# A change to a kernel

A Trainium2 kernel in raw Bass. Each change is traced through the code before it is run; then its result is given, and at the end why.

## The inputs

From the reference program:

~~~python
D_MODEL = 1024
BATCH = 1
SEQ = 1024
DEPTH = 1
DEC_BATCH = 1
DEC_SEQ = 64
PAST_LEN = 2048
CHUNK = 64
Q_BLOCK = 128
MIX_WIDTH = D_MODEL
DIFF_WIDTH = MIX_WIDTH // 2
SB_WIDTH = MIX_WIDTH - DIFF_WIDTH
DIFF_HEADS = 4
DIFF_QK_DIM = 64
DIFF_V_DIM = DIFF_WIDTH // DIFF_HEADS
DIFF_QK_WIDTH = DIFF_HEADS * 2 * DIFF_QK_DIM
SB_HEADS = 8
SB_HEAD_DIM = SB_WIDTH // SB_HEADS
IN_WIDTH = 2 * DIFF_QK_WIDTH + DIFF_WIDTH + 3 * SB_WIDTH
D_FF = -(-8 * D_MODEL // (3 * 256)) * 256
RMS_EPS = 1e-6
NEG_INF = -1e30
kernel_name = 'hymba_diff_stickbreak_stream_step'
_drawn_inputs = setup_inputs
def setup_inputs(seed: int = 0) -> dict:
    key = jax.random.key(seed)
    ks = jax.random.split(key, 20)
    f32 = jnp.float32
    nrm = lambda k, shape, scale: jax.random.normal(k, shape, f32) * scale
    return {
        'x_prompt': nrm(ks[0], (BATCH, SEQ, D_MODEL), 1.0),
        'x_sample': nrm(ks[1], (DEC_BATCH, DEC_SEQ, D_MODEL), 1.0),
        'cache_diff_k': nrm(ks[2], (DEPTH, DEC_BATCH, PAST_LEN, DIFF_HEADS, 2 * DIFF_QK_DIM), 1.0),
        'cache_diff_v': nrm(ks[3], (DEPTH, DEC_BATCH, PAST_LEN, DIFF_HEADS, DIFF_V_DIM), 1.0),
        'cache_sb_k': nrm(ks[4], (DEPTH, DEC_BATCH, PAST_LEN, SB_HEADS, SB_HEAD_DIM), 1.0),
        'cache_sb_v': nrm(ks[5], (DEPTH, DEC_BATCH, PAST_LEN, SB_HEADS, SB_HEAD_DIM), 1.0),
        'norm_attn_g': 1.0 + nrm(ks[6], (DEPTH, D_MODEL), 0.02),
        'w_in': nrm(ks[7], (DEPTH, D_MODEL, IN_WIDTH), D_MODEL ** -0.5),
        'lambda_q1': nrm(ks[8], (DEPTH, DIFF_QK_DIM), 0.1),
        'lambda_k1': nrm(ks[9], (DEPTH, DIFF_QK_DIM), 0.1),
        'lambda_q2': nrm(ks[10], (DEPTH, DIFF_QK_DIM), 0.1),
        'lambda_k2': nrm(ks[11], (DEPTH, DIFF_QK_DIM), 0.1),
        'diff_subln_g': 1.0 + nrm(ks[12], (DEPTH, DIFF_V_DIM), 0.02),
        'w_out': nrm(ks[13], (DEPTH, MIX_WIDTH, D_MODEL), MIX_WIDTH ** -0.5),
        'norm_ffn_g': 1.0 + nrm(ks[14], (DEPTH, D_MODEL), 0.02),
        'w_gate': nrm(ks[15], (DEPTH, D_MODEL, D_FF), D_MODEL ** -0.5),
        'w_up': nrm(ks[16], (DEPTH, D_MODEL, D_FF), D_MODEL ** -0.5),
        'w_down': nrm(ks[17], (DEPTH, D_FF, D_MODEL), D_FF ** -0.5),
        'norm_final_g': 1.0 + nrm(ks[18], (D_MODEL,), 0.02),
    }
def setup_inputs(seed=0):
    import zlib
    import numpy as np
    out = dict(_drawn_inputs(seed))
    spreads = {}
    factors = {'norm_attn_g': 2.734,
     'lambda_k1': 8.0,
     'lambda_q2': 8.0,
     'diff_subln_g': 6.046,
     'norm_ffn_g': 4.566,
     'norm_final_g': 8.402,
     'cache_diff_k': 8.0,
     'cache_diff_v': 8.0}
    for name, (base, spread) in spreads.items():
        noise = np.random.default_rng([zlib.crc32(name.encode()), seed]).standard_normal(out[name].shape)
        drawn = base * np.exp(spread * noise) if base else spread * noise
        out[name] = __import__('jax').numpy.asarray(drawn.astype(out[name].dtype))
    for name, factor in factors.items():
        out[name] = (out[name] * factor).astype(out[name].dtype)
    return out
~~~

## The kernel

This version passes the check below. Parts that the changes do not touch are left out, as marked.

~~~python
import itertools
import math
from contextlib import ExitStack
import concourse.bass as bass
from concourse import mybir
F32 = mybir.dt.float32
F32R = mybir.dt.float32r
ALU = mybir.AluOpType
ACT = mybir.ActivationFunctionType
AX = mybir.AxisListType
P = 128
CHUNK = 64
# ... lines 13 to 15 left out
BANK = 512
# ... lines 17 to 34 left out
def project(nc, t):
    dec, seq = t["dec"], t["seq"]
# ... lines 37 to 41 left out
    HT = seq // 2
    TT = HT // P
# ... lines 44 to 46 left out
    NPROD = 7
    NG = t["w_in"].shape[1] // (2 * BANK)
    M = NPROD * NG
# ... lines 50 to 53 left out
    for _ in range(NG - 1):
# ... lines 55 to 57 left out
    later = [(side, n) for n in range(4, M) for side in "ab"]
# ... lines 59 to 61 left out
    first_unit = [("q", 0), ("q", 1), ("k", 0), ("k", 1)]
    high_order += sum(n_parts[1:], []) + ["both"] + first_parts + later + first_unit
    low_order = [("w", 0), ("w", 1)] + n_parts[0] + [("own", 2), ("own", 3)] + [("w", k) for k in range(2, KD)]
    low_order += sum(n_parts[1:], []) + ["both"] + first_parts + later + first_unit
    sum_order = ["both", ("t1", 0), ("s1", 0), ("s1", 1), ("s1", 2), ("t2", 0), ("s1", 3)]
    sum_order += [("s2", r) for r in range(TT)] + ["s3", ("t3", 0), ("t4", 0), "s4"]
    sum_order += [(kind, g) for g in range(1, NG) for kind in ("t1", "t2", "t3", "t4")]
    copy_order = [("p1", 0, r) for r in range(TT)]
    copy_order += [x for g in range(NG) for x in
                   ([("p1", g, r) for r in range(TT)] if g else []) + [("sample", 2 * g)] +
                   [("p5", g, r) for r in range(TT)] + [("sample", 2 * g + 1)]]
    high, low, sum_of, copy_of = ({what: n + 1 for n, what in enumerate(order_of)}
                                  for order_of in (high_order, low_order, sum_order, copy_order))
    with ExitStack() as ctx:
        def sbuf(name, shape, dtype=F32):
            return ctx.enter_context(nc.sbuf_tensor(name, shape, dtype))
        def psum(name, shape):
            return ctx.enter_context(nc.psum_tensor(name, shape, F32))
        def sem(name):
            return ctx.enter_context(nc.semaphore(name))
        a_raw = sbuf("a_raw", [P, 7, HK, HT])
        a11, a12, a22, s3, s1, s2, s4 = (a_raw[:, j] for j in range(7))
# ... lines 84 to 95 left out
        squares, g_sb = (s4.rearrange("p a n -> p (a n)")[:, j * D:(j + 1) * D] for j in range(2))
        out_sb = t["staging"][:, 0:TT * BANK].rearrange("p (s n) -> p s n", n=BANK)
        ps_proj = psum("ps_proj", [P, NBANK, BANK])
        ps_s = psum("ps_s", [P, 3, BANK])
        x_loaded = [t["x_first_loaded"]] + [sem(f"x_loaded{i}") for i in range(1, 3)]
        w_first_loaded = [sem(f"w_first_loaded{i}") for i in range(4)]
        w_more_loaded = [sem(f"w_more_loaded{i}") for i in range(2)]
        g_loaded = sem("g_loaded")
        squared = sem("squared")
        rstd_done = sem("rstd_done")
        normed = sem("normed")
        turned = sem("turned")
        n_raw = sem("n_raw")
        highs_done = sem("highs_done")
        lows_done = sem("lows_done")
        sums_made = sem("sums_made")
        projected = sem("projected")
        copied = sem("copied")
        added = sem("added")
        summed = sem("summed")
        steps_cleared = sem("steps_cleared")
        steps_loaded, steps_stored = t["steps_loaded"], t["steps_stored"]
        steps_made = sem("steps_made")
# ... lines 119 to 128 stand in the diff
            return x[:, j * BANK:min((j + 1) * BANK, x.shape[1])]
        first_scale = QSCALE / SLOPES[0]
        def slot(n):
            x = t["shared"][:, n % 2 * 4 * HK * BANK:(n % 2 + 1) * 4 * HK * BANK]
            return [x[:, j * HK * BANK:(j + 1) * HK * BANK].rearrange("p (k n) -> p k n", k=HK) for j in range(4)]
        def factors(n):
            g, q = divmod(n, NPROD)
            b11, b21, b12, b22, t2 = (w_raw[:, s] for s in PLACES[g])
            return ((a11, b11), (a12, b21), (s1, b11), (s2, t2), (s3, b12), (a22, b21), (s4, b22))[q]
        def landed(g, b):
            if g:
                return w_first_loaded[b], 16 * (g + 1)
            return w_more_loaded[b - 2], 16
        def result(n, r):
            return 2 * r + n if n < 2 else TT * n + r
        result_of = {result(n, r): (n, r) for n in range(M) for r in range(TT)}
        def bank(n, r):
            return ps_proj[:, result(n, r) % NBANK]
        def done(n, r):
            return result(n, r) + 1
        def adds(n, r, last=True):
            g, q = divmod(n, NPROD)
            ahead, each = {1: (0, 1), 3: (TT, 2), 4: (3 * TT, 2), 5: (5 * TT, 1), 6: (6 * TT, 1)}[q]
            return TT * NPROD * g + ahead + each * r + (each if last else 1)
# ... lines 153 to 161 left out
        @block.sync
        def _(sp):
# ... lines 164 to 169 left out
            def load_w(g, b):
                if g:
                    sp.wait_ge(lows_done, low["b", NPROD * (g - 1) + 2 + b])
# ... lines 173 to 177 left out
            def store_half(c, n, col, upper, s):
                sp.wait_ge(added, adds(n, TT - 1))
# ... lines 180 to 183 left out
            def store_sample(m):
                sp.wait_ge(summed, m + 1)
# ... lines 186 to 199 left out
            def load_first_unit():
                sp.wait_ge(lows_done, low["a", M - 1])
# ... lines 202 to 216 left out
            for g in range(NG):
                more = g + 1 < NG
# ... lines 219 to 232 left out
                if g == 0:
                    sp.wait_ge(lows_done, low["both"])
# ... lines 235 to 246 left out
        @block.gpsimd
# ... lines 248 to 274 left out
        @block.scalar
        def _(act):
# ... lines 277 to 303 left out
            def copy_5(g, r):
                act.wait_ge(projected, done(NPROD * g + 2, r))
                if g:
                    act.wait_ge(added, adds(NPROD * g - 1, r))
# ... lines 308 to 310 left out
            def store(g, upper, r):
                act.wait_ge(added, adds(NPROD * g + (5 if upper else 6), r))
# ... lines 313 to 381 left out
            for n in range(2, M):
# ... lines 383 to 388 left out
                if n == M - 1:
                    nc.scalar.preload_act_table_set("natural_log_exp_and_others")
                    act.wait_ge(g_loaded, 80 + 64)
                    wait_product(act, M - 2)
                    for what in first_unit[0:3]:
                        high_unit(what)
                    store(g, 0, 0)
                    high_unit(first_unit[3])
# ... lines 397 to 400 left out
                if n + 2 < M:
# ... lines 402 to 405 left out
                if q in (5, 6):
                    for r in range(TT - 1 if n == M - 1 else 0, TT):
                        store(g, int(q == 5), r)
        @block.vector
        def _(dve):
# ... lines 411 to 419 left out
            def low_n(p):
                t0, n = rows[p]
                for j in range(2):
# ... lines 423 to 427 left out
                    nc.vector.tensor_tensor(lo, turned_values(p, j), hi.bitcast(F32), ALU.subtract).then_inc(lows_done, 1)
            def low_first(k):
                dve.wait_ge(highs_done, high["w", k])
                _, _, hi, lo = slot(k // HK)
                nc.vector.tensor_tensor(lo[:, k % HK], w_raw[:, k // HK, k % HK], hi[:, k % HK].bitcast(F32),
                                        ALU.subtract).then_inc(lows_done, 1)
# ... lines 434 to 436 left out
            def low_both():
                dve.wait_ge(highs_done, high["both"])
                hi, lo = (s_parts[:, 2 * HK:, a:a + dec] for a in (0, dec))
                nc.vector.tensor_tensor(lo, s_raw[:, 0], hi.bitcast(F32), ALU.subtract).then_inc(lows_done, 1)
# ... lines 441 to 457 left out
            def sum_t(g, k):
                b11, b21, b12, b22, t2 = (w_raw[:, s] for s in PLACES[g])
                if k == 1:
                    dve.wait_ge(lows_done, low["b", NPROD * g] if g else low["w", HK - 1])
                    dve.wait_ge(*landed(g, 2))
                    nc.vector.tensor_tensor(b11, b12, b11, ALU.subtract).then_inc(sums_made, 1)
                elif k == 2:
                    dve.wait_ge(*landed(g, 3))
                    dve.wait_ge(sums_made, sum_of["t1", g])
                    if g:
                        dve.wait_ge(lows_done, low["b", NPROD * g - 1])
# ... lines 469 to 472 left out
                else:
                    dve.wait_ge(sums_made, sum_of["t2", g])
                    dve.wait_ge(lows_done, low["b", NPROD * g + 1] if g else low["w", KD - 1])
                    nc.vector.tensor_tensor(b21, b21, t2, ALU.subtract).then_inc(sums_made, 1)
            def low_a(n, what, cols=slice(None)):
                hi, lo, _, _ = slot(n)
                dve.wait_ge(highs_done, high[what])
                nc.vector.tensor_tensor(lo[:, :, cols], factors(n)[0][:, :, cols], hi[:, :, cols].bitcast(F32),
                                        ALU.subtract).then_inc(lows_done, 1)
            def low_b(n):
                _, _, hi, lo = slot(n)
                dve.wait_ge(highs_done, high["b", n])
                nc.vector.tensor_tensor(lo, factors(n)[1], hi.bitcast(F32), ALU.subtract).then_inc(lows_done, 1)
            def low_sum(n, r):
                low_a(n, (("s1", "s2")[n - 2], r), slice(r * P, (r + 1) * P))
            def add(n, r):
# ... lines 489 to 491 left out
                if q == 1:
# ... lines 493 to 495 left out
                    nc.vector.tensor_tensor(c11[:, r], ps, c12[:, r], ALU.add).then_inc(added, 1)
                elif q == 3:
                    dve.wait_ge(copied, copy_of["p5", g, r])
                    dve.wait_ge(added, adds(NPROD * g + 1, r))
                    nc.vector.tensor_tensor(c12[:, r], ps, c12[:, r], ALU.add).then_inc(added, 1)
                    dve.wait_ge(added, adds(n, r, False))
                    nc.vector.tensor_tensor(c22[:, r], c22[:, r], c12[:, r], ALU.add).then_inc(added, 1)
                elif q == 4:
                    dve.wait_ge(added, adds(n - 1, r))
                    if g:
                        dve.wait_ge(stored[r], 32 * g)
                    nc.vector.tensor_tensor(out_sb[:, r], ps, c12[:, r], ALU.add).then_inc(added, 1)
                    dve.wait_ge(added, adds(n, r, False))
                    nc.vector.tensor_tensor(c12[:, r], ps, c22[:, r], ALU.add).then_inc(added, 1)
                elif q == 5:
                    dve.wait_ge(added, adds(n - 1, r))
                    nc.vector.tensor_tensor(out_sb[:, r], ps, out_sb[:, r], ALU.add).then_inc(added, 1)
                else:
                    dve.wait_ge(added, adds(NPROD * g + 3, r))
                    dve.wait_ge(stored[r], 32 * g + 16)
                    nc.vector.tensor_tensor(out_sb[:, r], ps, c22[:, r], ALU.add).then_inc(added, 1)
            def low_unit(what):
# ... lines 518 to 520 left out
                if kind == "q":
# ... lines 522 to 526 left out
                    nc.vector.scalar_tensor_tensor(lo, x, first_scale, hi, ALU.mult,
                                                   ALU.subtract).then_inc(lows_done, 1)
                else:
                    nc.vector.tensor_tensor(lo, ps_s[:, 2 * j], hi, ALU.subtract).then_inc(lows_done, 1)
            def add_low_rows(m):
                dve.wait_ge(copied, copy_of["sample", m])
                nc.vector.tensor_tensor(s_out[:], sample_bank(m)[dec:2 * dec], s_out[:], ALU.add).then_inc(summed, 1)
# ... lines 534 to 538 left out
            for k in (2, 3):
                nc.vector.tensor_copy(slot(0)[2][:, k], w_raw[:, 0, k]).then_inc(lows_done, 1)
            for k in (2, 3):
                dve.wait_ge(lows_done, low["own", k])
                _, _, hi, lo = slot(0)
                nc.vector.tensor_tensor(lo[:, k], w_raw[:, 0, k], hi[:, k].bitcast(F32),
                                        ALU.subtract).then_inc(lows_done, 1)
# ... lines 546 to 588 left out
            for n in range(2, M):
                g, q = divmod(n, NPROD)
                if n == M - 1:
                    low_unit(first_unit[0])
                    low_unit(first_unit[1])
                if q not in (0, 2):
                    for r in range(TT):
                        add(n, r)
                        if n == M - 1 and r < 2:
                            low_unit(first_unit[2 + r])
                if n > 2 and q in (1, 6):
                    add_low_rows(2 * g + q // 6)
                if n + 2 < M:
# ... lines 602 to 615 left out
        @block.tensor
        def _(pe):
# ... lines 618 to 627 left out
            def turn_unit(j):
                pe.wait_ge(g_loaded, 80 + 64)
                if j:
                    pe.wait_ge(summed, 2 * (NG - 1) + 1)
# ... lines 632 to 645 left out
            def free_bank(n, r):
                if result(n, r) >= NBANK:
# ... lines 648 to 651 left out
                    else:
                        pe.wait_ge(added, adds(old, row, q != 3))
                return bank(n, r)
            def multiply_sample(n):
                g, q = divmod(n, NPROD)
                j, f, first = {0: (0, 0, True), 1: (0, 1, False), 4: (1, 0, True), 6: (1, 2, False)}[q]
                if first and g:
                    pe.wait_ge(summed, 2 * (g - 1) + j + 1)
                elif n == 0:
                    pe.wait_ge(lows_done, low["n", SAMPLE, 1])
                elif n == 4:
                    pe.wait_ge(n_raw, 2 * NT)
                elif n == 6:
                    pe.wait_ge(lows_done, low["both"])
# ... lines 666 to 680 left out
            for r in range(TT):
                for k in range(KD):
# ... lines 683 to 685 left out
                    if k % HK == 0:
                        if r == TT - 1:
                            multiply_sample(n)
                        pe.wait_ge(lows_done, low["n", r, n])
                        res = free_bank(n, r)
                    if r == 0:
                        pe.wait_ge(lows_done, low["w", k])
                    last = passes(n, r, k % HK, res, k % HK == 0)
                    if k % HK == HK - 1:
                        last.then_inc(projected, 1)
            for n in range(2, M):
                g, q = divmod(n, NPROD)
                for r in range(TT):
                    if r == TT - 1 and q in (0, 1, 4, 6):
                        multiply_sample(n)
                    if n in (2, 3):
                        pe.wait_ge(lows_done, low[("s1", "s2")[n - 2], r])
                    if r == 0:
                        pe.wait_ge(lows_done, low["b", n])
                    res = free_bank(n, r)
                    for k in range(HK):
                        if n == 2 and r == 0 and k == 2:
                            turn(8, 0)
                            turn(8, 1)
                        last = passes(n, r, k, res, k == 0)
# ... lines 711 to 716 stand in the diff
    landed = t["m_loaded"][i % 2]
    sp.dma_start(t["md"][0:n, i % 2], t["mixed"][t0:t0 + n, 0:half]).then_inc(landed, 16)
    sp.dma_start(t["ms_raw"][:, i % 2, :, 0:n],
                 t["mixedT"].rearrange("(k p) n -> p k n", p=P)[:, :, t0:t0 + n]).then_inc(landed, 16)
    if t0 == t["seq"]:
        sp.dma_start(t["m1"], t["mixed1"][t0:t0 + n, :]).then_inc(landed, 16)
def norm_heads_dve(nc, dve, t, i):
    NT = t["seq"] // P + 1
    n = P if i < NT - 1 else t["dec"]
    NH = t["mixed1"].shape[1] // P
    combined = t["combined"]
    d = t["md"][0:n, i % 2]
    dh = d.rearrange("p (h v) -> p h v", h=NH)
    squares = t["squares_m"][0:n]
    dve.wait_ge(t["m_loaded"][i % 2], 32 * (i // 2 + 1) + (16 if i == NT - 1 else 0))
    if i == NT - 1:
        nc.vector.tensor_tensor(d, t["m1"][0:n], d, ALU.add).then_inc(t["lam_combined"], 1)
        dve.wait_ge(t["lam_combined"], 1)
    if i >= 1:
        dve.wait_ge(combined, 5 * i - 3)
    nc.vector.tensor_tensor(squares, d, d, ALU.mult).then_inc(combined, 1)
    dve.wait_ge(combined, 5 * i + 1)
    nc.vector.tensor_reduce(t["head_sq"][0:n, i % 2], squares.rearrange("p (h v) -> p h v", h=NH),
# ... lines 740 to 758 left out
def attend(nc, t):
    seq, dec, past = t["seq"], t["dec"], t["past"]
    NU, ND, SPU = 8, 4, 5
    NSTEP, SB0 = NU * SPU, ND * SPU
    LIVE = past + dec
    KW = seq + LIVE
    NB = seq // P
    HALF = (NB + 1) * P
    SLOT = 2 * HALF
    VT = NB + -(-LIVE // P)
# ... lines 769 to 786 left out
    def parts(x):
        if is_sample(x):
            return [(NB, 0, LIVE)]
# ... lines 790 to 798 left out
    def blocks(x):
        if is_sample(x):
            return [(0, k // P, 0, k, min(P, LIVE - k)) for k in range(0, LIVE, P)]
# ... lines 802 to 853 left out
        for kind, table in (("prep", prep_at), ("shift", shift_at), ("wout", wout_at)):
# ... lines 855 to 865 left out
    def slot_of(e):
        return t["raw_order"][e % RAW]
    def prep_count(piece):
        return PREPS * piece[0] + piece[1] + 1 - MADE
    def turned_count(piece):
        return (PREPS - 2) * piece[0] + sum(what != "q" for what, _, _, _ in pieces[:piece[1] + 1]) - MADE // 2
    def shift_count(piece):
        return len(SHIFTED) * (piece[0] - ND) + SHIFTED.index(piece[1]) + 1
    def raw_loads(kind, piece):
        if kind == "prep":
            return 2 if pieces[piece[1]][0] == "qk" else 1
        if kind == "shift":
            where, r, _, _ = vpieces[piece[1]]
            return 2 if where == "sample" else 3 if r == 0 else 1
        return 1
    raw_landed = []
    for e, (kind, piece) in enumerate(raw_list):
        raw_landed.append((raw_landed[e - RAW] if e >= RAW else 0) + 16 * raw_loads(kind, piece))
    t["raw_final"] = {slot_of(e): raw_landed[e] for e in range(len(raw_list))}
    with ExitStack() as ctx:
        def sbuf(name, shape, dtype=F32):
            return ctx.enter_context(nc.sbuf_tensor(name, shape, dtype))
        def psum(name, shape):
# ... lines 889 to 894 stand in the diff
        qS_lo = [sbuf(f"qS_lo{b}", [P, P], F32R)[:] for b in range(2)]
        v = [sbuf(f"v{b}", [P, VT, P])[:] for b in range(2)]
        v_last = [sbuf(f"v_last{b}", [P, NB + 1])[:] for b in range(2)]
# ... lines 898 to 908 stand in the diff
        lam_rows = sbuf("lam_rows", [P, 1])
        zero_row = sbuf("zero_row", [1, P])
        ps_z = psum("ps_z", [P, RING, BANK])
        ps_aT = psum("ps_aT", [P, 2, 4, P])
        ps_o = psum("ps_o", [P, 2, BANK])
        raw_loaded = t["raw_loaded"]
        v_near = [sem(f"v_near{b}") for b in range(2)]
        v_far = [sem(f"v_far{b}") for b in range(2)]
        v_last_loaded = [sem(f"v_last_loaded{b}") for b in range(2)]
        wo_hi_done = sem("wo_hi_done")
        wo_lo_done = sem("wo_lo_done")
        lam_dve = t["lam_dve"]
        lam_act = sem("lam_act")
        zeroed = sem("zeroed")
        tables = sem("tables")
        near_done = sem("near_done")
        lowest_scaled = sem("lowest_scaled")
        far_done = sem("far_done")
        stripes = sem("stripes")
        masks = sem("masks")
        prep_turned = sem("prep_turned")
        prep_hi = sem("prep_hi")
        prep_lo = sem("prep_lo")
        scored = sem("scored")
        biased = sem("biased")
        kept = sem("kept")
        weights = sem("weights")
        inverted = sem("inverted")
        ratio_done = sem("ratio_done")
        ready = sem("ready")
        shifted = sem("shifted")
        a_turned = sem("a_turned")
        a_copied = sem("a_copied")
# ... lines 942 to 948 stand in the diff
            return 32 if j < 2 else 80
        @block.sync
        def _(sp):
            def load_raw(e):
                kind, piece = raw_list[e]
                if e == READY:
                    for slot in range(4, 7):
                        sp.wait_ge(t["stored"][slot], t["stored_all"][slot])
                if e < RAW:
                    for slot in t["raw_order"][2:e + 1]:
                        sp.wait_ge(t["stored"][slot], t["stored_all"][slot])
                if e >= RAW:
                    old, gone = raw_list[e - RAW]
                    if old == "prep" and pieces[gone[1]][0] == "q":
                        sp.wait_ge(prep_lo, prep_count(gone))
                    elif old == "prep":
                        sp.wait_ge(prep_turned, turned_count(gone))
                    elif old == "shift":
                        sp.wait_ge(shifted, shift_count(gone))
                    else:
                        sp.wait_ge(wo_lo_done, gone + 1)
                slot, landed = raw[:, slot_of(e)], raw_loaded[slot_of(e)]
                if kind == "wout":
# ... lines 972 to 1054 left out
                    load_raw(loaded)
                    loaded += 1
                if i == FIRST:
                    load_values(0)
                if i % SPU == 1 and 0 < i and (i + 4) // SPU < NU:
                    load_values((i + 4) // SPU)
                if 0 <= i - 2:
                    store(i - 2)
                if i == NSTEP - 3:
                    sp.dma_start(t["subln"][:], t["diff_subln_g"].partition_broadcast(P)) \
                        .then_inc(t["subln_loaded"], 16)
                if NSTEP - 2 <= i < NSTEP:
                    for s in range(4):
                        sp.wait_ge(o_stored[s], 32 * len(range(s, i - 2, 4)))
                    for slot in (i - NSTEP + 2, i - NSTEP + 4):
                        kind, last = raw_list[max(e for e in range(len(raw_list)) if slot_of(e) == slot)]
                        if kind == "wout":
                            sp.wait_ge(wo_lo_done, last + 1)
                        elif kind == "shift":
                            sp.wait_ge(shifted, shift_count(last))
                        else:
                            sp.wait_ge(prep_lo, prep_count(last))
                    load_mixed(t, sp, i - NSTEP + 2)
# ... lines 1078 to 1083 stand in the diff
            for k, a in enumerate(HALVES):
# ... lines 1085 to 1090 stand in the diff
                    nc.gpsimd.memset(off, 0).then_inc(zeroed, 1)
            pool.wait_ge(zeroed, 10)
            def scale_lowest(x):
                pool.wait_ge(tables, 4)
                pool.wait_ge(biased, seg0[x + 1])
                nc.gpsimd.tensor_scalar(lowest[:, x % 4], lowest[:, x % 4], SLOPES[x // SPU], 0.0, ALU.mult,
                                        ALU.add).then_inc(lowest_scaled, 1)
            def make_masks():
                pool.wait_ge(biased, seg0[SB0])
                pool.wait_ge(tables, 4)
                nc.gpsimd.memset(near[:], 0.0).then_inc(stripes, 1)
                pool.wait_ge(stripes, 1)
                nc.gpsimd.affine_select(out=near[:, seq - P:], in_=near[:, seq - P:], compare_op=ALU.is_gt, fill=1.0,
                                        base=0, pattern=[[-1, P]], channel_multiplier=1).then_inc(masks, 1)
                pool.wait_ge(masks, 1)
                nc.gpsimd.memset(far[:], 0.0).then_inc(stripes, 1)
                pool.wait_ge(stripes, 2)
                for k, a in enumerate(HALVES):
                    pool.wait_ge(masks, k + 1)
                    nc.gpsimd.affine_select(out=far[a:a + CHUNK, past:], in_=far[a:a + CHUNK, past:],
                                            compare_op=ALU.is_gt, fill=1.0, base=0, pattern=[[-1, CHUNK]],
                                            channel_multiplier=1).then_inc(masks, 1)
                pool.wait_ge(masks, 3)
# ... lines 1114 to 1117 left out
        @block.scalar
        def _(act):
# ... lines 1120 to 1141 left out
            def exps(x, j):
# ... lines 1143 to 1145 left out
                if is_sample(x):
                    r, h, n, at, low = 0, 0, LIVE, 0, len(units(x)) - 1
                else:
                    r, h = divmod(j, 2)
                    _, off, n = parts(x)[r]
                    at, low = h * HALF + off, 4 * r + 2 * h + len(segments(n)) - 1
                act.wait_ge(lowest_scaled, x + 1)
                nc.scalar.activation(z(x, at, n), z(x, at, n), ACT.Exp, bias=lowest[:, x % 4, low:low + 1],
# ... lines 1154 to 1229 left out
        @block.vector
        def _(dve):
# ... lines 1232 to 1259 left out
            def near_distances():
                dve.wait_ge(tables, 2)
                last = near[:, seq - P:]
                nc.vector.scalar_tensor_tensor(last, last, -1.0, last, ALU.mult, ALU.max).then_inc(near_done, 1)
                dve.wait_ge(near_done, 1)
                nc.vector.memset(near[0:CHUNK, seq - CHUNK:], MASKED).then_inc(near_done, 1)
            def far_distances():
                dve.wait_ge(tables, 4)
                last = far[:, past:]
                nc.vector.scalar_tensor_tensor(last, last, -1.0, last, ALU.mult, ALU.max).then_inc(far_done, 1)
            def read_scores(x, j):
# ... lines 1271 to 1282 left out
                for h in range(banks(x)):
                    s = seg0[x] + banks(x) * j + h
                    if is_sample(x):
                        table, low = far[:, a:a + m], c
                    else:
                        at = seq - n + a
                        table, low = near[:, at:at + m], 4 * r + 2 * h + c
                    start = 3e38
                    if c:
                        dve.wait_ge(biased, s - banks(x) + 1)
                        start = lowest[:, x % 4, low - 1:low]
                    dve.wait_ge(scored, s + 1)
                    nc.vector.tensor_tensor_reduce(z(x, h * HALF + off + a, m), ps_z[:, (e + h) % RING, 0:m], table,
                                                   1.0, start, ALU.add, ALU.min,
                                                   lowest[:, x % 4, low:low + 1]).then_inc(biased, 1)
# ... lines 1298 to 1320 left out
            def survive(x, j):
                if is_sample(x):
                    at, n, mask, segs = 0, LIVE, far[:], seg0[x + 1]
                else:
                    r, h = divmod(j, 2)
                    _, off, n = parts(x)[r]
                    at, mask = h * HALF + off, near[:, seq - n:]
# ... lines 1328 to 1398 left out
        @block.tensor
        def _(pe):
# ... lines 1401 to 1410 left out
                        pe.wait_ge(biased, s)
                    else:
                        pe.wait_ge(kept, s - seg0[SB0])
            def prepare(piece):
                u, j = piece
                what = pieces[j][0]
                if what == "q":
                    return
                e = raw_of["prep", piece]
                bank = bank_of["prep", piece]
                pe.wait_ge(raw_loaded[slot_of(e)], raw_landed[e])
                release(bank)
                ps = ps_z[:, bank % RING]
                n, m = (2, dec) if what == "qk" else (4, P)
                for k in range(n):
                    last = nc.tensor.transpose(ps[:, k * P:k * P + m], raw[0:m, slot_of(e), k], t["ident"][0:m, 0:m])
                last.then_inc(prep_turned, 1)
            def score(x, j):
                u = x // SPU
                r, a, m, c = units(x)[j]
                b = parts(x)[r][0]
                e = bank_of["score", (x, j)]
                if j == 0 and x % SPU == 0 and u:
# ... lines 1434 to 1439 stand in the diff
                if is_sample(x):
                    release(e)
                    out = ps_z[:, e % RING, 0:m]
                    k_hi, k_lo = kT_hi[u % 2][:, seq + a:seq + a + m], kT_lo[u % 2][:, seq + a:seq + a + m]
                    nc.tensor.matmul(out, qS_hi[u % 2], k_hi, start=True, stop=False)
                    nc.tensor.matmul(out, qS_hi[u % 2], k_lo, start=False, stop=False)
                    nc.tensor.matmul(out, qS_lo[u % 2], k_hi, start=False, stop=True).then_inc(scored, 1)
                    return
                release(e)
                release(e + 1)
                rows = [slice(h, h + CHUNK) for h in HALVES]
                outs = [ps_z[:, (e + h) % RING, 0:m] for h in range(2)]
                q_hi = [qT_hi[u % 2][p, b * P:(b + 1) * P] for p in rows]
                q_lo = [t["even_last"][p] if u % 2 == 0 and b == NB - 1 else qT_lo[u % 2][p, b * P:(b + 1) * P]
                        for p in rows]
                k_hi, k_lo = ([k[u % 2][p, a:a + m] for p in rows] for k in (kT_hi, kT_lo))
                for h in range(2):
                    nc.tensor.matmul(outs[h], q_hi[h], k_hi[h], start=True, stop=False)
                for h in range(2):
                    nc.tensor.matmul(outs[h], q_hi[h], k_lo[h], start=False, stop=False)
                for h in range(2):
                    nc.tensor.matmul(outs[h], q_lo[h], k_hi[h], start=False, stop=True).then_inc(scored, 1)
            def turn(x, g):
# ... lines 1463 to 1477 left out
            def values(G):
# ... lines 1479 to 1484 left out
                            pe.wait_ge(v_near[u % 2], 32 * (u // 2 + 1))
                        if is_sample(x):
                            pe.wait_ge(v_far[u % 2], 80 * (u // 2 + 1))
                    elif x % SPU == 0:
                        pe.wait_ge(shifted, shift_count((u, SHIFTED[1])))
                    elif is_sample(x):
                        pe.wait_ge(shifted, shift_count((u, SHIFTED[2])))
                    if x >= 2:
                        pe.wait_ge(o_done, x - 1)
                for i, (r, k, h, _, m) in enumerate(groups(x)[g]):
                    w = aT[0:m, G % AT, i]
                    n = parts(x)[r][2]
                    first, final = k == 0, (k + 1) * P >= n
                    val = v[u % 2][0:m, (NB if is_sample(x) else 0) + k]
                    out = ps_o[:, x % 2]
                    if is_diff(x):
                        last = nc.tensor.matmul(out[:, r * P:(r + 1) * P], w, val, start=first, stop=final)
                    elif is_sample(x):
                        for a in HALVES:
                            last = nc.tensor.matmul(out[a:a + CHUNK, 0:dec], val[:, a:a + CHUNK], w[:, a:a + CHUNK],
                                                    start=first, stop=final)
                    else:
                        a = h * CHUNK
# ... lines 1508 to 1513 stand in the diff
                    for j in turned_now:
                        turn(i, j)
                    for j in turned_now:
                        if grp0[i] + j >= LAG:
                            values(grp0[i] + j - LAG)
                    for j in slots:
                        if i == NSTEP and j < LAG:
                            values(len(owner) - LAG + j)
                    for j in slots:
                        if 0 <= i + SCORE < NSTEP and j < len(units(i + SCORE)):
                            score(i + SCORE, j)
                    for piece in pieces_of(i, s):
                        prepare(piece)
def halves_of(t0, n, half):
    out = []
    for h in range(2):
        a, b = max(t0, h * half), min(t0 + n, (h + 1) * half)
        if a < b:
            out.append((h, a - h * half, a - t0, b - a))
    return out
def mix(nc, t):
    tiles = [token_tiles(t["seq"], t["dec"])[i] for i in mix_order(t["seq"])]
    NT = len(tiles)
# ... lines 1537 to 1541 left out
    with ExitStack() as ctx:
        def sbuf(name, shape, dtype=F32):
            return ctx.enter_context(nc.sbuf_tensor(name, shape, dtype))
        def psum(name, shape):
            return ctx.enter_context(nc.psum_tensor(name, shape, F32))
        def sem(name):
            return ctx.enter_context(nc.semaphore(name))
# ... lines 1549 to 1583 left out
        TH = t["half"]
# ... lines 1585 to 1588 left out
        block = ctx.enter_context(nc.Block())
        @block.sync
# ... lines 1591 to 1612 left out
        @block.gpsimd
# ... lines 1614 to 1627 left out
        @block.scalar
# ... lines 1629 to 1673 left out
        @block.vector
# ... lines 1675 to 1755 left out
        @block.tensor
# ... lines 1757 to 1847 left out
def feed(nc, t):
    seq, dec = t["seq"], t["dec"]
# ... lines 1850 to 1854 left out
    TH = t["half"]
    near = seq - TH
# ... lines 1857 to 1859 left out
    NU = NF
    NPROD = 7
    M = NPROD * NU
# ... lines 1863 to 1865 left out
    HT = seq // 2
    TT = HT // P
    GROUPS = [range(k, min(k + 4, NP)) for k in range(0, NP, 4)]
    NG = len(GROUPS)
# ... lines 1870 to 1876 left out
    def steps_until(q, k):
        return (q * NG + k // 4 + 1) * TT
    def summed(name, q, r):
        return TT * sum(name in names for names in TAKEN_BY[:q]) + r + 1
    def step_of(q, r):
        return (q * NG + NG - 1) * TT + r + 1
    def last_group(q):
        return entry_of[q, GROUPS[-1][0]]
    with ExitStack() as ctx:
        def sbuf(name, shape, dtype=F32):
            return ctx.enter_context(nc.sbuf_tensor(name, shape, dtype))
        def psum(name, shape):
            return ctx.enter_context(nc.psum_tensor(name, shape, F32))
        def sem(name):
            return ctx.enter_context(nc.semaphore(name))
# ... lines 1892 to 1978 left out
        sample_summed = sem("sample_summed")
# ... lines 1980 to 1994 left out
        block = ctx.enter_context(nc.Block())
# ... lines 1996 to 2008 left out
        @block.sync
        def _(sp):
# ... lines 2011 to 2038 left out
            def load_entry(e):
# ... lines 2040 to 2046 left out
                elif e == 3:
                    sp.wait_ge(w_lo_done, M)
# ... lines 2049 to 2053 left out
                a_raw, b_raw = raw(e)
# ... lines 2055 to 2057 left out
                sp.dma_start(a_raw, t["s_dram"][A_PLACE[q], k]).then_inc(landed, 16)
# ... lines 2059 to 2099 left out
            sp.wait_ge(w_lo_done, M)
# ... lines 2101 to 2121 left out
        @block.gpsimd
        def _(pool):
            for m in range(2, M):
# ... lines 2125 to 2145 left out
        @block.scalar
        def _(act):
# ... lines 2148 to 2159 left out
            def split_n(k):
                src = (spare, raw_n[0][0], raw_n[0][1], raw_n[1][0], raw_n[1][1])[k - 2]
                cols = slice(near if k == 2 else 0, TH)
# ... lines 2163 to 2183 left out
            def high_sample():
                act.wait_ge(sample_loaded, 16)
                nc.scalar.copy(sample[:, 0:NF, 0:dec], sample_raw).then_inc(sample_hi_done, 1)
                act.wait_ge(sample_summed, 1)
                nc.scalar.copy(sample[:, NF:, 0:dec], sample_sum).then_inc(sample_hi_done, 1)
            def square(c):
# ... lines 2190 to 2192 left out
                if i < NT - 1:
                    for name, q in (("y12", 5), ("y11", 2)) if i < TT else (("y21", NPROD - 1), ("y22", 5)):
                        act.wait_ge(corners[name], summed(name, q, i % TT))
# ... lines 2196 to 2200 left out
            for n in range(M):
# ... lines 2202 to 2206 left out
                if n + RING - 2 < M:
# ... lines 2208 to 2219 left out
        @block.vector
        def _(dve):
            def sum_n(k):
                rest = slice(near, TH)
# ... lines 2224 to 2240 left out
            def split_n(k):
                src = (spare, raw_n[0][0], raw_n[0][1], raw_n[1][0], raw_n[1][1])[k - 2]
                cols = slice(near if k == 2 else 0, TH)
# ... lines 2244 to 2329 left out
            def add_even_odd():
# ... lines 2331 to 2333 left out
                nc.vector.tensor_tensor(sample_sum, pairs[:, :, 0], pairs[:, :, 1], ALU.add).then_inc(sample_summed, 1)
# ... lines 2335 to 2339 left out
            def add_result(q, r):
# ... lines 2341 to 2346 left out
                for name in TAKEN_BY[q]:
                    if summed(name, q, r) > TT:
                        dve.wait_ge(corners[name], summed(name, q, r) - TT)
# ... lines 2350 to 2432 left out
        @block.tensor
        def _(pe):
# ... lines 2435 to 2453 left out
            def free_bank(n):
# ... lines 2455 to 2460 left out
                else:
                    q, r = divmod(n - NBANK, TT)
                    last = TAKEN_BY[q][-1]
                    pe.wait_ge(corners[last], summed(last, q, r))
# ... lines 2465 to 2496 left out
            for q in range(NPROD):
                for g in range(NG):
# ... lines 2499 to 2506 left out
def encoder_step(nc, t):
    D = t["x_prompt"].shape[1]
    tiles = token_tiles(t["seq"], t["dec"])
    T = t["seq"] + t["dec"]
    with (
        nc.sbuf_tensor("ident", [P, P], F32) as ident,
        nc.sbuf_tensor("neg_half", [P, 4], F32) as neg_half,
        nc.sbuf_tensor("lam", [P, 8], F32) as lam,
        nc.semaphore("lam_dve") as lam_dve,
        nc.sbuf_tensor("staging", [P, 3 * D], F32) as staging,
        nc.sbuf_tensor("shared", [P, 2 * D * D // P], F32R) as shared,
        nc.semaphore("m_loaded0") as m_loaded0,
        nc.semaphore("m_loaded1") as m_loaded1,
        nc.semaphore("pair_loaded0") as pair_loaded0,
        nc.semaphore("pair_loaded1") as pair_loaded1,
        nc.semaphore("parts_split_hi") as n_hi,
        nc.semaphore("parts_split_lo") as n_lo,
        nc.semaphore("part_sums") as sums,
        nc.sbuf_tensor("subln", [P, P], F32) as subln,
        nc.sbuf_tensor("head_stats", [P, 3, 2, t["mixed1"].shape[1] // P], F32) as head_stats,
        ExitStack() as ctx,
    ):
        stored = [ctx.enter_context(nc.semaphore(f"stored{i}")) for i in range(7)]
        raw_loaded = [ctx.enter_context(nc.semaphore(f"raw_loaded{i}")) for i in range(6)]
        o_stored = [ctx.enter_context(nc.semaphore(f"o_stored{i}")) for i in range(4)]
        t.update(lam_dve=lam_dve)
        t.update(ident=ident, neg_half=neg_half, lam=lam, staging=staging, shared=shared)
# ... lines 2534 to 2536 left out
        for name in ("subln_loaded", "subln_scaled", "lam_combined", "combined", "head_rstd_done", "w_sums",
                     "w_hi_done", "w_lo_done", "multiplied"):
            t[name] = ctx.enter_context(nc.semaphore(f"shared_{name}"))
# ... lines 2540 to 2547 left out
        t["y_stored"] = ctx.enter_context(nc.semaphore("y_stored"))
        for name in ("steps_loaded", "steps_stored"):
            t[name] = ctx.enter_context(nc.semaphore(name))
        t["h_stored"] = [ctx.enter_context(nc.semaphore(f"h_stored{i}")) for i in range(3)]
# ... lines 2552 to 2563 left out
                          for i in range(2)]
        t["raw_order"] = [4, 5, 0, 1, 2, 3]
        upper = D * D // P
        t["wo_hi"], t["wo_lo"] = ([shared[:, a + (k % (D // P // 2)) * D + (0 if k < D // P // 2 else upper):][:, 0:D]
                                   for k in range(D // P)] for a in (0, D * D // P // 2))
        KW = t["seq"] + t["past"] + t["dec"]
        ends = list(itertools.accumulate((upper, KW, KW, t["seq"], t["seq"] - P)))
        assert ends[-1] <= shared.shape[1]
        t["even_k"] = [shared[:, a:a + KW] for a in ends[0:2]]
        t["even_q"] = [shared[:, a:b] for a, b in zip(ends[2:4], ends[3:5])]
        cleared = ctx.enter_context(nc.semaphore("cleared"))
        t["x_first_loaded"] = ctx.enter_context(nc.semaphore("x_first_loaded"))
        with nc.Block() as block:
            @block.sync
            def _(sp):
                sp.dma_start(staging[:, 0:D], t["x_prompt"][0:P, :]).then_inc(t["x_first_loaded"], 16)
            @block.gpsimd
            def _(pool):
                nc.gpsimd.memset(ident[:], 0.0).then_inc(cleared, 1)
                nc.gpsimd.memset(neg_half[:], -0.5).then_inc(cleared, 1)
                pool.wait_ge(cleared, 2)
                nc.gpsimd.affine_select(out=ident[:], in_=ident[:], compare_op=ALU.not_equal, fill=1.0, base=0,
                                        pattern=[[-1, P]], channel_multiplier=1).then_inc(cleared, 1)
                pool.wait_ge(cleared, 3)
# ... lines 2588 to 2595 stand in the diff
            nc.sbuf_tensor("blocks", [P, 5 * WIDTH], F32) as blocks,
            nc.sbuf_tensor("parts_early", [P, 6 * WIDTH], F32R) as parts_early,
            nc.psum_tensor("ps_feed", [P, 4, 2, BANK], F32) as ps,
        ):
            t["ps"] = ps
            def block_of(i):
                return blocks[:, i * WIDTH:(i + 1) * WIDTH].rearrange("p (k n) -> p k n", k=HK)
            t["raw_n"] = [[block_of(3), block_of(4)], [block_of(0), block_of(1)]]
            t["spare"], t["blocks"], t["half"] = block_of(2), blocks, TH
            areas = [parts_early[:, i * 2 * WIDTH:(i + 1) * 2 * WIDTH] for i in range(3)]
            areas += [shared[:, i * 2 * WIDTH:(i + 1) * 2 * WIDTH] for i in range(3)]
            t["areas"] = areas
            t["part_hi"], t["part_lo"] = ([x[:, s * WIDTH:(s + 1) * WIDTH].rearrange("p (k n) -> p k n", k=HK)
                                           for x in areas] for s in range(2))
            t["pair_raw"] = [staging[:, 0:2 * D].rearrange("p (k n) -> p k n", k=D // P),
                             blocks[:, 2 * WIDTH:2 * WIDTH + 2 * D].rearrange("p (k n) -> p k n", k=D // P)]
            t["s1"], t["s2"] = (staging[:, 2 * D + a * HK * P:2 * D + (a + 1) * HK * P]
                                .rearrange("p (k n) -> p k n", k=HK) for a in range(2))
            at = 6 * WIDTH + 2 * HK * P
            t["ring_first"] = [None, [shared[:, at + a * HK * P:at + (a + 1) * HK * P]
                                      .rearrange("p (k n) -> p k n", k=HK) for a in range(2)]]
            mix(nc, t)
            feed(nc, t)
_INS = ['x_prompt', 'x_sample', 'cache_diff_k', 'cache_diff_v', 'cache_sb_k', 'cache_sb_v', 'norm_attn_g', 'w_in',
# ... lines 2620 to 2629 left out
    seq, dec, past, D = xp.shape[1], xs.shape[1], ck.shape[2], xp.shape[2]
# ... lines 2631 to 2654 left out
        for kind in "kv":
# ... lines 2656 to 2672 left out
~~~

## The check

Each version is built for the chip and then run in the instruction-level simulator with its race detector on. The run must end, and the outputs must be finite and agree with the reference within bounds. A version can fail by a data race, a semaphore race, a deadlock, NaN or inf, wrong values, a read of memory that it has not written, or a refusal by the build. The simulator fills memory that was never written with NaN and refuses most reads of bytes that still belong to an earlier tile. The race detector takes semaphore waits and drains, with what follows from them, as order. Queue order serves between TensorE's matmuls and transposes, except in the row-tile case below; on another engine it does not order a compute instruction's write after an earlier compute instruction's read, whatever the distance. It also counts as data races, when nothing orders them, two engines on one PSUM bank and 32-partition quadrant, reads included; two matmuls from different row tiles of one tiling mode into one bank and quadrant; and two Pool instructions in which different Q7 cores both read or both write the same 16 partitions, the cores being counted from each operand's start partition. A wait on an engine's compute instruction covers its earlier compute instructions. Most reads of SBUF or PSUM bytes last written under another tensor's name are refused, padding included.

## Change 1, to the kernel above

~~~diff
--- before.py
+++ after.py
@@ -119,10 +119,10 @@
         stored = t["stored"]
         early = s_raw[:].rearrange("p a k n -> p (a k n)")[:, 0:6 * CHUNK].rearrange("p (j n) -> p j n", n=CHUNK)
         lambdas, lam_prod = early[:, 0:4], early[:, 4:6]
-        block = ctx.enter_context(nc.Block())
+        block = t["block"]
         def first_raw(what):
             kind, j = what
-            return a_raw[:, 2 * j + (kind == "k"), 0]
+            return a_raw[:, 3 + 2 * j + (kind == "k"), 0]
         def first_half(parts, what):
             kind, j = what
             x = t["even_" + kind][parts]
@@ -711,6 +711,10 @@
                     last.then_inc(projected, 1)
                     if n == M - 1 and r < 2:
                         turn_unit(r)
+        t["unit_split"] = lows_done, low[first_unit[-1]]
+        t["factors_split"] = lows_done, low["a", M - 1]
+        t["sample_summed"] = summed, 2 * NG
+        t["rows_added"] = added, adds(M - 1, TT - 1)
 def load_mixed(t, sp, i):
     t0, n = token_tiles(t["seq"], t["dec"])[mix_order(t["seq"])[i]]
     half = t["mixed1"].shape[1]
@@ -889,6 +893,9 @@
             return ctx.enter_context(nc.psum_tensor(name, shape, F32))
         def sem(name):
             return ctx.enter_context(nc.semaphore(name))
+        near = sbuf("near", [P, seq])
+        far = sbuf("far", [P, LIVE])
+        lowest = sbuf("lowest", [P, 4, 8])
         kT_hi, kT_lo = ([t["even_k"][a], sbuf(name, [P, KW], F32R)[:]] for a, name in enumerate(("kT_hi", "kT_lo")))
         qT_hi, qT_lo = ([t["even_q"][a], sbuf(name, [P, seq], F32R)[:]] for a, name in enumerate(("qT_hi", "qT_lo")))
         qS_hi = [sbuf(f"qS_hi{b}", [P, P], F32R)[:] for b in range(2)]
@@ -898,11 +905,8 @@
         raw = t["staging"][:].rearrange("p (s i n) -> p s i n", s=RAW, n=P)
         lam = t["lam"]
         z_arena = sbuf("z", [P, ZS, SLOT])
-        near = sbuf("near", [P, seq])
-        far = sbuf("far", [P, LIVE])
         aT = sbuf("aT", [P, AT, 4, P])
         o_sb = sbuf("o_sb", [P, 4, 2 * P])
-        lowest = sbuf("lowest", [P, 4, 8])
         row_sum = sbuf("row_sum", [P, 4, 2, 2])
         inv_sum = sbuf("inv_sum", [P, 4, 2, 2])
         ratio = sbuf("ratio", [P, 4, 2])
@@ -942,7 +946,7 @@
         a_used = sem("a_used")
         o_done = sem("o_done")
         o_stored = t["o_stored"]
-        block = ctx.enter_context(nc.Block())
+        block = t["block"]
         def z(x, at, n):
             return z_arena[:, x % ZS, at:at + n]
         def shift_stage(j):
@@ -1078,6 +1082,7 @@
             store(NSTEP - 1, 0)
         @block.gpsimd
         def _(pool):
+            pool.wait_ge(*t["factors_split"])
             nc.gpsimd.memset(lowest[:], 0.0).then_inc(tables, 1)
             nc.gpsimd.iota(near[:], [[-1, seq]], base=seq - P, channel_multiplier=1,
                            allow_small_or_imprecise_dtypes=True).then_inc(tables, 1)
@@ -1085,6 +1090,7 @@
                 pool.wait_ge(tables, k + 2)
                 nc.gpsimd.iota(far[a:a + CHUNK], [[-1, LIVE]], base=past, channel_multiplier=1,
                                allow_small_or_imprecise_dtypes=True).then_inc(tables, 1)
+            pool.wait_ge(*t["sample_summed"])
             for q in qS_hi + qS_lo:
                 for a in HALVES:
                     off = q[a:a + CHUNK, CHUNK - a:P - a].bitcast(mybir.dt.uint32)
@@ -1434,6 +1440,8 @@
                     pe.wait_ge(prep_lo, prep_count((u, 3)))
                 if j == 0 and is_sample(x):
                     pe.wait_ge(prep_lo, prep_count((u, PREPS - 1)))
+                if x == 0 and j == 1:
+                    pe.wait_ge(*t["rows_added"])
                     if u < 2:
                         pe.wait_ge(zeroed, 10)
                 m = max(m, WIDE)
@@ -1508,6 +1516,7 @@
                         last = nc.tensor.matmul(out[a:a + CHUNK, r * P:(r + 1) * P], val[:, a:a + CHUNK], w,
                                                 start=first, stop=final)
                 last.then_inc(a_used, 1)
+            pe.wait_ge(*t["unit_split"])
             for i in iterations:
                 for s, slots in enumerate(SLICES):
                     turned_now = [j for j in slots if 0 <= i < NSTEP and j < len(groups(i))]
@@ -2588,8 +2597,10 @@
         with nc.sbuf_tensor("s_out", [t["dec"], BANK], F32) as s_out, \
                 nc.sbuf_tensor("even_last", [P, P], F32R) as even_last:
             t["s_out"], t["even_last"] = s_out, even_last
-            project(nc, t)
-            attend(nc, t)
+            with nc.Block() as block:
+                t["block"] = block
+                project(nc, t)
+                attend(nc, t)
         TH, HK = T // 2, D // P // 2
         WIDTH = HK * TH
         with (
~~~

### Trace

1. The hunks in order.
 - Project's `block` becomes `t["block"]`, and `first_raw` moves from `a_raw` slots 0..3 to slots 3..6.
 - At the end of `project`, four pairs of (semaphore, value) go into `t`. They name `lows_done` (twice), `summed` and `added`.
 - `near`, `far` and `lowest` become the first SBUF tensors of `attend`, and their old places are deleted.
 - Attend's `block` becomes `t["block"]`.
 - Pool gets a wait before `memset(lowest)` and another before the `qS` memsets.
 - `score` gets a wait on `rows_added`, inserted above the `if u < 2` lines.
 - The PE loop of attend starts with a wait on `unit_split`.
 - `encoder_step` opens one Block around both calls.

2. What the one Block removes. Before, each phase entered its Block last on its own `ExitStack`, so the Block closed before that phase's semaphores and tensors were released. Now `project` returns, and its stack unwinds, with the Block still open. Attend's memory and semaphores follow with only waits between the phases.

3. New `first_raw`. Sizes: D=1024, HK=4, HT=512, so one `a_raw` slot is 4*512*4 = 8192 B and the whole is 57344 B. Indices are 3 + 2j + (kind == "k"), which gives 3, 4, 5, 6. All are inside 7 slots. Slots 3..6 are s3, s1, s2, s4. Are these still in use when the loads come? `load_first_unit` waits `low["a", M - 1]`. The factor of n = M-1 is s4, and the other three belong to q = 4, 2, 3, whose lows are earlier on DVE. Each low has waited for its high on ACT. The new place closes.

4. Pool's first writes. `near` takes 4096 B, `far` 2112*4 = 8448 B, `lowest` 128 B, together 12672 B. If the allocator reuses the start of `a_raw`, this is a11 and the first part of a12, and not the new `first_raw` slots, which begin at byte 24576. `factors_split` is `low["a", M - 1]`, after the last reads by DVE and, through the highs, by ACT. This is evidently why `first_raw` moved. The operands are SBUF and legal for Pool.

5. `qS`. After 12672 come kT_hi and kT_lo (12544 each, to 37760), qT_hi and qT_lo (to 45952), then four tensors of 512 B to 48000. In `a_raw` that is slot 5, beyond its first 2048 B, which end at 43008. The memsets wait `summed >= 2*NG`, which DVE reaches after the last adds and the four `low_unit` calls. This closes.

6. PSUM. IN_WIDTH = 3072, so NG = 3, M = 21, TT = 4. Results of n = 20 are 80..83. NBANK is not printed. With `ps_s` at three banks, at most five remain; with five, results 80..83 are banks 0, 1, 2, 3. DVE runs add r=0, a low unit, add r=1, a low unit, then adds r=2 and r=3. `unit_split` is the low of `first_unit[-1]`, issued after add r=1, so banks 0 and 1 are free for `score(0, 0)`. `rows_added`, at j == 1, covers banks 2 and 3. The values fit. The bank numbers of attend's first scores and preps are in left-out lines.

7. The `zeroed` wait. It now stands under `if x == 0 and j == 1`, so the sample steps lose it. Could `qS` be read unzeroed? PE waits `zeroed >= 10` once at x = 0, and every later matmul is behind it on the same queue, so u = 0 and u = 1 are both covered. Could it hang? Eight of the ten increments are Pool's, and they need only DVE work of project. The other two are in left-out lines. Pool itself waits for ten before `scale_lowest`, and the first `exps` needs that, so they cannot come after the first exps. The printed lines show no cycle.

8. `v[0]` takes 48000 to 60800 and so covers `first_raw("k", 1)` at 49152 to 51200. Its DMA is on SP. `store_sample` makes SP wait on `summed`. If the last one stands before attend's loads, DVE has passed all low units by then. SP's order of calls is partly left out, so this is not settled either way. The places of c11 and c12, whose stores may still be reading, are left out too.

9. The exported semaphores. `project` has:
 `def sem(name): return ctx.enter_context(nc.semaphore(name))`
 and `lows_done = sem("lows_done")`, `summed = sem("summed")`, `added = sem("added")`. Their scope is project's `ExitStack`, which ends with the function. Attend waits on them afterwards: Pool on `lows_done` and `summed`, PE on `lows_done` and `added`. Are they still owned then? The context has exited, so they are released. Attend then enters about thirty semaphores of its own. Every other semaphore used by two phases (`stored`, `raw_loaded`, `o_stored` and `lam_dve` among them) is entered in `encoder_step` and outlives the phase. These three are not.

10. What follows. The Trainium skill's overview gives 256 hardware semaphores per NeuronCore, a finite set; it does not say when a released one is handed out again or cleared. If a released number goes to an attend name, the wait on `added` can be met by increments of that new name as well as by project's. Attend's other names then also begin on numbers that slow engines of project still increment or wait on, because no barrier separates the phases. If release puts out a clear, the clear stands inside the open Block, with nothing ordering it after the waits still to come on PE, Pool, ACT or SP. This closes if attend is handed none of the released numbers and none is cleared while the Block is open. The old nesting, Block inside and semaphores outside, closed the Block before the release, and the diff adds no barrier in its place.

11. Other neighbours. `near_distances` still waits `tables >= 2`, `far_distances` and `scale_lowest` `tables >= 4`, and Pool's order of increments is unchanged. The bytes of `lowest` are written in full before use.

12. Weighing. The memory waits are fitted closely to banks and bytes (steps 4 to 6), and the shifted `zeroed` wait does no visible harm. The weak place is the lifetime of `lows_done`, `summed` and `added`, along with all other project semaphores released inside the open Block. The likeliest first failure is a semaphore race. Next is an SBUF data race between late project stores and attend's buffers. A pass remains possible if semaphore numbers are neither reused nor cleared.

Verdict before the run: it fails with a semaphore race (chance of passing: 30 in 100).

### Result

The version passed the check.

## Why change 1 passed

A near version failed with a data race:

~~~text
PsumBankConflict: PSUM bank conflict (core 0): PE WRITE(ps_z) and the earlier DVE READ(ps_proj) both use PSUM bank 2, partitions 0-31, and nothing orders them: the earlier instruction is DVE instruction #194 and engine PE is only synchronized with DVE instructions through #193.
Prior Instruction I-1196 : DVE TensorTensor wait:S[stored2]>=80 out=[dt.float32@staging_set+1024:[[3072, 128], [1, 512]]] in=[dt.float32@ps_proj_set+1024:[[2560, 128], [1, 512]], dt.float32@c_sb_set+5120:[[6144, 128], [1, 512]]] op=AluOpType.add  update:S[added]++1
[cut]
~~~

From that version to this one:

~~~diff
--- before.py
+++ after.py
@@ -120,7 +120,4 @@
         early = s_raw[:].rearrange("p a k n -> p (a k n)")[:, 0:6 * CHUNK].rearrange("p (j n) -> p j n", n=CHUNK)
         lambdas, lam_prod = early[:, 0:4], early[:, 4:6]
-        t["unit_split"] = lows_done, low[first_unit[-1]]
-        t["factors_split"] = lows_done, low["a", M - 1]
-        t["sample_summed"] = summed, 2 * NG
         block = t["block"]
         def first_raw(what):
@@ -715,4 +712,8 @@
                     if n == M - 1 and r < 2:
                         turn_unit(r)
+        t["unit_split"] = lows_done, low[first_unit[-1]]
+        t["factors_split"] = lows_done, low["a", M - 1]
+        t["sample_summed"] = summed, 2 * NG
+        t["rows_added"] = added, adds(M - 1, TT - 1)
 def load_mixed(t, sp, i):
     t0, n = token_tiles(t["seq"], t["dec"])[mix_order(t["seq"])[i]]
@@ -1440,4 +1441,6 @@
                 if j == 0 and is_sample(x):
                     pe.wait_ge(prep_lo, prep_count((u, PREPS - 1)))
+                if x == 0 and j == 1:
+                    pe.wait_ge(*t["rows_added"])
                     if u < 2:
                         pe.wait_ge(zeroed, 10)
~~~

With one Block around both phases, one place that can break is PSUM. `ps_z` takes banks that project's last adds on DVE still read through `ps_proj`. The message's partition step of 2560 words is five banks, so n = 20 puts results 80 to 83 in banks 0 to 3. DVE runs add 0, a low unit, add 1, the last low unit, add 2, add 3. `unit_split` ends at that last low unit, which frees banks 0 and 1 only.

The near version had no wait that put PE behind add 2 before its write to bank 2. Its message shows exactly this: DVE #194 reads bank 2, its `stored2` >= 80 is `32 * g + 16` for g = 2 and r = 2, and PE is synchronized only through #193. Here PE stops at `if x == 0 and j == 1:` for `adds(M - 1, TT - 1)`, which is 56 + 24 + 3 + 1 = 84, add 3 itself. The wait on `zeroed` now follows it, and Pool's `qS` memsets come after `sample_summed`, so PE is likely also behind the last `add_low_rows`; which bank that reads is not printed.

The rule comes from the check and the PSUM page: two engines on one bank and quadrant need an order, reads included. The closed Block supplied it in the kernel before the change.

On a chip. No chip run of this version is shown, and a pass in the simulator leaves that open.

The trace in hindsight. Step 6 reached the deciding line with the right banks; steps 10 and 12 overrode it, building on the scope that step 9 states correctly. Step 10 wrote "If a released number goes to an attend name" and step 12 ranked that conjecture first, though no printed line shows a number reused or a clear emitted at release. What the code does show is that the exported pairs keep the semaphore objects themselves, with counts such as 84 that project's own increments reach. The near version supports this: its message counts PE synchronized through DVE #193, the point that `unit_split` gives after `project` returned. How the builder treats released semaphores in general stays unshown.

Step 7 asked only whether the moved `zeroed` wait could leave `qS` unzeroed or hang, and its answers hold. Step 5 had noted that the eight memsets wait for `sample_summed`; neither step drew from this that the moved wait likely also orders PE after project's last sample sum. Step 8's open question about late loads and stores produced no failure in the simulator; the lines that order them are left out.

To carry over. When a barrier between two phases is replaced by individual waits, list the last reader of each PSUM bank in the old phase and compare its place in the engine's order with the wait before the new phase's first write to that bank. A conjecture about how the builder recycles released semaphores should not outrank accesses that the printed lines order.
